# Hi/lo split of half of the gate projection in the fill phase, with clock-warming transposes before the fill

A Trainium2 kernel in raw Bass, reviewed for correctness before it was run.

## The reference

~~~python
import jax, jax.numpy as jnp
from jax import lax
import numpy as np
D_MODEL = 2048
BATCH = 1
SEQ = 512
DEPTH = 1
CHUNK = 64
Q_BLOCK = 128
D_MIX = D_MODEL
FOX_WIDTH = D_MIX // 2
GLA_WIDTH = D_MIX - FOX_WIDTH
FOX_HEAD_DIM = 128
FOX_HEADS = FOX_WIDTH // FOX_HEAD_DIM
GLA_HEADS = 4
GLA_DV = GLA_WIDTH // GLA_HEADS
GLA_DK = GLA_DV // 2
GLA_KEY_WIDTH = GLA_HEADS * GLA_DK
GLA_GATE_RANK = 16
GLA_GATE_TEMP = 16.0
D_FF = 4 * D_MODEL
N_MOD = 6
EPS = 1e-6
IN_SIZES = (FOX_WIDTH, FOX_WIDTH, FOX_WIDTH, FOX_HEADS,
            GLA_KEY_WIDTH, GLA_KEY_WIDTH, GLA_WIDTH, GLA_GATE_RANK, GLA_WIDTH)
IN_OFFSETS = tuple(int(o) for o in np.cumsum(IN_SIZES)[:-1])
D_IN_PROJ = int(sum(IN_SIZES))
kernel_name = "hymba_fox_gla_sandwich_adaln_block"
def rmsnorm(x, g):
    xf = x.astype(jnp.float32)
    y = xf * lax.rsqrt(jnp.mean(xf * xf, axis=-1, keepdims=True) + EPS)
    return (y * g.astype(jnp.float32)).astype(x.dtype)
def head_rmsnorm(x, g):
    xf = x.astype(jnp.float32)
    y = xf * lax.rsqrt(jnp.mean(xf * xf, axis=-1, keepdims=True) + EPS)
    return (y * g.astype(jnp.float32)).astype(x.dtype)
def forgetting_attention(q, k, v, log_f):
    s = q.shape[1]
    scale = FOX_HEAD_DIM ** -0.5
    cum = jnp.transpose(jnp.cumsum(log_f, axis=1), (0, 2, 1))
    neg = jnp.finfo(jnp.float32).min
    outs = []
    for i in range(s // Q_BLOCK):
        q0, q1 = i * Q_BLOCK, (i + 1) * Q_BLOCK
        qb, kb, vb = q[:, q0:q1], k[:, :q1], v[:, :q1]
        logits = jnp.einsum('bqhd,bkhd->bhqk', qb, kb,
                            preferred_element_type=jnp.float32) * scale
        bias = cum[:, :, q0:q1, None] - cum[:, :, None, :q1]
        q_pos = jnp.arange(q0, q1)[:, None]
        k_pos = jnp.arange(q1)[None, :]
        logits = jnp.where(q_pos >= k_pos, logits + bias, neg)
        p = jax.nn.softmax(logits, axis=-1)
        outs.append(jnp.einsum('bhqk,bkhd->bqhd', p.astype(vb.dtype), vb))
    return jnp.concatenate(outs, axis=1)
def gla_chunk_causal(q, k, v, log_a):
    b, s, h, dk = q.shape
    dv = v.shape[-1]
    nc = s // CHUNK
    qc = q.reshape(b, nc, CHUNK, h, dk).astype(jnp.float32) * (dk ** -0.5)
    kc = k.reshape(b, nc, CHUNK, h, dk).astype(jnp.float32)
    vc = v.reshape(b, nc, CHUNK, h, dv).astype(jnp.float32)
    la = log_a.reshape(b, nc, CHUNK, h, dk)
    cum = jnp.cumsum(la, axis=2)
    total = cum[:, :, -1]
    k_dec = kc * jnp.exp(total[:, :, None] - cum)
    u = jnp.einsum('bnchk,bnchv->nbhkv', k_dec, vc)
    decay = jnp.transpose(jnp.exp(total), (1, 0, 2, 3))
    def step(state, inp):
        d_n, u_n = inp
        state = d_n[..., None] * state + u_n
        return state, state
    init = jnp.zeros((b, h, dk, dv), jnp.float32)
    _, states = lax.scan(step, init, (decay, u))
    o = jnp.einsum('bnchk,nbhkv->bnchv', qc, states)
    return o.reshape(b, s, h, dv).astype(v.dtype)
def token_mixer(h, w_in, b_fgate, w_gla_a2, b_gla_a2, g_fox_out, g_gla_out, w_out):
    b, s, _ = h.shape
    proj = h @ w_in
    fq, fk, fv, ff, gq, gk, gv, ga, gr = jnp.split(proj, IN_OFFSETS, axis=-1)
    log_f = jax.nn.log_sigmoid((ff + b_fgate).astype(jnp.float32))
    fox = forgetting_attention(fq.reshape(b, s, FOX_HEADS, FOX_HEAD_DIM),
                               fk.reshape(b, s, FOX_HEADS, FOX_HEAD_DIM),
                               fv.reshape(b, s, FOX_HEADS, FOX_HEAD_DIM), log_f)
    fox = head_rmsnorm(fox, g_fox_out).reshape(b, s, FOX_WIDTH)
    log_a = jax.nn.log_sigmoid((ga @ w_gla_a2 + b_gla_a2).astype(jnp.float32)) / GLA_GATE_TEMP
    gla = gla_chunk_causal(gq.reshape(b, s, GLA_HEADS, GLA_DK),
                           gk.reshape(b, s, GLA_HEADS, GLA_DK),
                           gv.reshape(b, s, GLA_HEADS, GLA_DV),
                           log_a.reshape(b, s, GLA_HEADS, GLA_DK))
    gla = head_rmsnorm(gla, g_gla_out).reshape(b, s, GLA_WIDTH) * jax.nn.silu(gr)
    return jnp.concatenate([fox, gla], axis=-1) @ w_out
def squared_relu_mlp(h, w_mlp_in, w_mlp_out):
    return jnp.square(jax.nn.relu(h @ w_mlp_in)) @ w_mlp_out
def setup_inputs(seed: int = 0) -> dict:
    key = jax.random.key(seed)
    ks = jax.random.split(key, 20)
    nrm = lambda k, shape, s: jax.random.normal(k, shape, jnp.float32) * s
    gain = lambda k, shape: 1.0 + nrm(k, shape, 0.02)
    L = DEPTH
    return {
        "x": nrm(ks[0], (BATCH, SEQ, D_MODEL), 1.0),
        "c": nrm(ks[1], (BATCH, D_MODEL), 1.0),
        "w_ada": nrm(ks[2], (L, D_MODEL, N_MOD * D_MODEL), 0.5 * D_MODEL ** -0.5),
        "b_ada": nrm(ks[3], (L, N_MOD * D_MODEL), 0.02),
        "g_pre_mix": gain(ks[4], (L, D_MODEL)),
        "g_post_mix": gain(ks[5], (L, D_MODEL)),
        "w_in": nrm(ks[6], (L, D_MODEL, D_IN_PROJ), D_MODEL ** -0.5),
        "b_fgate": 2.0 + nrm(ks[7], (L, FOX_HEADS), 0.1),
        "w_gla_a2": nrm(ks[8], (L, GLA_GATE_RANK, GLA_KEY_WIDTH), GLA_GATE_RANK ** -0.5),
        "b_gla_a2": nrm(ks[9], (L, GLA_KEY_WIDTH), 0.02),
        "g_fox_out": gain(ks[10], (L, FOX_HEADS, FOX_HEAD_DIM)),
        "g_gla_out": gain(ks[11], (L, GLA_HEADS, GLA_DV)),
        "w_out": nrm(ks[12], (L, D_MIX, D_MODEL), D_MIX ** -0.5),
        "g_pre_mlp": gain(ks[13], (L, D_MODEL)),
        "g_post_mlp": gain(ks[14], (L, D_MODEL)),
        "w_mlp_in": nrm(ks[15], (L, D_MODEL, D_FF), D_MODEL ** -0.5),
        "w_mlp_out": nrm(ks[16], (L, D_FF, D_MODEL), D_FF ** -0.5),
    }
def reference(x, c, w_ada, b_ada, g_pre_mix, g_post_mix, w_in, b_fgate, w_gla_a2,
              b_gla_a2, g_fox_out, g_gla_out, w_out, g_pre_mlp, g_post_mlp,
              w_mlp_in, w_mlp_out):
    c_act = jax.nn.silu(c)
    for i in range(DEPTH):
        mod = (c_act @ w_ada[i] + b_ada[i])[:, None, :]
        shift_m, scale_m, gate_m, shift_f, scale_f, gate_f = jnp.split(mod, N_MOD, axis=-1)
        h = rmsnorm(x, g_pre_mix[i]) * (1.0 + scale_m) + shift_m
        y = token_mixer(h, w_in[i], b_fgate[i], w_gla_a2[i], b_gla_a2[i],
                        g_fox_out[i], g_gla_out[i], w_out[i])
        x = x + gate_m * rmsnorm(y, g_post_mix[i])
        h = rmsnorm(x, g_pre_mlp[i]) * (1.0 + scale_f) + shift_f
        y = squared_relu_mlp(h, w_mlp_in[i], w_mlp_out[i])
        x = x + gate_f * rmsnorm(y, g_post_mlp[i])
    return x
_drawn_inputs = setup_inputs
def setup_inputs(seed=0):
    import zlib
    import numpy as np
    out = dict(_drawn_inputs(seed))
    spreads = {}
    factors = {'g_pre_mix': 6.624,
     'g_post_mix': 21.421,
     'b_fgate': 6.149,
     'b_gla_a2': 8.0,
     'g_fox_out': 200.0,
     'g_gla_out': 70.855,
     'g_pre_mlp': 84.828,
     'g_post_mlp': 106.097}
    for name, (base, spread) in spreads.items():
        noise = np.random.default_rng([zlib.crc32(name.encode()), seed]).standard_normal(out[name].shape)
        drawn = base * np.exp(spread * noise) if base else spread * noise
        out[name] = __import__('jax').numpy.asarray(drawn.astype(out[name].dtype))
    for name, factor in factors.items():
        out[name] = (out[name] * factor).astype(out[name].dtype)
    return out
~~~

## The kernel before

This version passed the check below.

Parts that the change does not touch are left out, as marked.

~~~python
from contextlib import ExitStack
import numpy as np
import concourse.bass as bass
from concourse import mybir
F32 = mybir.dt.float32
F32R = mybir.dt.float32r
ALU = mybir.AluOpType
ACT = mybir.ActivationFunctionType
AX_X = mybir.AxisListType.X
P = 128
KIB = 1024
def build_block(nc, x, c, w_ada, b_ada, g_pre_mix, g_post_mix, w_in, b_fgate, w_gla_a2, b_gla_a2,
                g_fox_out, g_gla_out, w_out, g_pre_mlp, g_post_mlp, w_mlp_in, w_mlp_out, out):
    _, SEQ, D = x.shape
    KT = D // P
    TB = SEQ // P
    FOX_HEADS, FOX_DIM = g_fox_out.shape[1:]
    GLA_HEADS, GLA_DV = g_gla_out.shape[1:]
    RANK, GLA_KEYS = w_gla_a2.shape[1:]
    GLA_DK = GLA_KEYS // GLA_HEADS
    FOX_WIDTH = FOX_HEADS * FOX_DIM
    GLA_WIDTH = GLA_HEADS * GLA_DV
    D_FF = w_mlp_in.shape[2]
    CHUNK = 64
    NCH = SEQ // CHUNK
    EPS = 1e-6
    GATE_TEMP = 16.0
    MASKED = float(np.finfo(np.float32).min)
    assert FOX_DIM == P and GLA_DK == P and GLA_DV == 2 * P and SEQ == 512 and KT == 16
    FF_COL = 3 * FOX_WIDTH
    GQ_COL = FF_COL + FOX_HEADS
    GK_COL = GQ_COL + GLA_KEYS
    GV_COL = GK_COL + GLA_KEYS
    GA_COL = GV_COL + GLA_WIDTH
    GR_COL = GA_COL + RANK
    TILES = 6
    FOX_GROUPS = FOX_HEADS // 2
    GROUPS = FOX_GROUPS + GLA_HEADS
    QA, QB, KA, KB, VA, VB = range(6)
    GK, GV0, GV1, GR0, GR1, GQ = range(6)
    GLA_TILES = TILES - 1
    MM_G = KT // 2
    MM_O = KT // 4
    CG = D // 512
    FBLK = 512
    FBS = D_FF // FBLK
    HALF = SEQ // 2
    M_OUT = GROUPS * MM_G
    M_MLP = M_OUT + CG * MM_O
    M_END = M_MLP + FBS * MM_O
    GROUP_DMAS = 4
    RAW_OUT = 16 * GROUP_DMAS * (GROUPS * MM_G // 2)
    RAW_MLP = RAW_OUT + 16 * (CG * MM_O // 2)
    SHIFT_M, SCALE_M, GATE_M, SHIFT_F, SCALE_F, GATE_F = [n * D for n in range(6)]
    Q_GF = 1
    S_BLOCKS = KT // 4
    M_BLOCKS = 2 * S_BLOCKS
    F_ITEMS, G_ITEMS = KT // 2, KT // 4
    AM_BLOCK = 17
    F_USED = AM_BLOCK * M_BLOCKS
    G_USED = F_USED + FOX_GROUPS * F_ITEMS
    F_IN = 32 * M_BLOCKS
    G_IN = F_IN + 32 * FOX_GROUPS * F_ITEMS // 2
    F_COL = M_BLOCKS
    G_COL = F_COL + FOX_GROUPS
# ... lines 66 to 72 left out
    with ExitStack() as ctx:
        base = 16512
        R_A = base
        R_B = R_A + 64 * KIB
        R_C = R_B + 32 * KIB
        R_G = R_C + 48 * KIB
        R_T = R_G + 12 * KIB
        R_AD = R_G + 32 * KIB
        R_GG = R_AD + 16 * KIB
        R_K = R_GG + 8 * KIB
# ... lines 83 to 92 left out
        HID_AT = (R_B, R_G)
# ... lines 94 to 100 left out
        v_raw = [at(f"v_raw{s}", [P, 2, 1024], RAW2_AT[s]) for s in range(5)]
        v_op = [at(f"v_op{s}", [P, 2, 1024], R_C + 8 * KIB * (0, 1, 3, 2)[s], F32R) for s in range(4)]
        w_raw = [at(f"w_raw{s}", [P, 2048], R_C + 8 * KIB * s) for s in range(2)]
        w_hi = [at(f"w_hi{s}", [P, 2048], R_C + 8 * KIB * (2 + s), F32R) for s in range(2)]
        w_lo = [at(f"w_lo{s}", [P, 2048], R_C + 8 * KIB * (4 + s), F32R) for s in range(2)]
        m1_hi = [at("m1_hi", [P, 2048], R_AD, F32R), *w_hi]
        m1_lo = [at("m1_lo", [P, 2048], R_AD + 8 * KIB, F32R), *w_lo]
        grp = at("grp", [P, TILES, SEQ], R_G)
        y = at("y", [P, TB, D], R_G)
        am_item = [at(f"am_item{s}", [P, 4, 512], (R_AD, R_AD + 8 * KIB, R_G, R_G + 8 * KIB)[s]) for s in range(4)]
        am_acc = [at(f"am_acc{s}", [P, 512], (R_T + 12 * KIB, R_T + 14 * KIB, R_C + 6 * KIB)[s]) for s in range(3)]
        am_odd = at("am_odd", [P, 512], R_C + 14 * KIB)
        FILL_AT = (R_C + 16 * KIB, R_C + 32 * KIB, R_C + 24 * KIB, R_C + 40 * KIB)
        fill_w = [at(f"fill_w{u}", [P, 2, GLA_HEADS, P], FILL_AT[u // 2] + 4 * KIB * (u % 2)) for u in range(MM_G)]
        fill_hi = [at(f"fill_hi{n}", [P, 2, GLA_HEADS, P], R_GG + 4 * KIB * n, F32R) for n in range(2)]
        fill_lo = [at(f"fill_lo{u}", [P, 2, GLA_HEADS, P], FILL_AT[u // 2] + 4 * KIB * (u % 2), F32R) for u in range(MM_G)]
        gq_item = at("gq_item", [P, 4, GLA_HEADS * P], R_B + 16 * KIB)
        gq_acc = at("gq_acc", [P, GLA_HEADS * P], R_B + 26 * KIB)
        rows_a = at("rows_a", [6 * KT, P], R_G + 16 * KIB)
        rows_c = at("rows_c", [KT, P], R_B)
        rows_b = at("rows_b", [20, P], R_G + 16 * KIB + 512)
        wm_raw = at("wm_raw", [P, KT, 40], R_T + 8 * KIB)
        g_prod = at("g_prod", [P, KT, 40], R_G + 17 * KIB)
        g_sum = at("g_sum", [P, 40], R_T + 11 * KIB)
        g_col = at("g_col", [40, 1], R_T + 11 * KIB + 512)
        f_z = at("f_z", [40, SEQ], R_T + 4 * KIB)
        f_a = at("f_a", [40, SEQ], R_T + 6 * KIB)
        cumb = [at(f"cumb{n}", [P, SEQ], R_T + 2 * KIB * n) for n in range(2)]
        bias = at("bias", [P, SEQ], R_T + 4 * KIB)
        logit = at("logit", [P, SEQ], R_T + 6 * KIB)
        prob = at("prob", [P, SEQ], R_T + 8 * KIB)
        prob_t = at("prob_t", [P, SEQ], R_T + 10 * KIB)
        fv_tok = at("fv_tok", [P, 2, TB, P], R_T + 12 * KIB)
        f_o = at("f_o", [P, P], R_T + 16 * KIB)
        f_junk = at("f_junk", [P, P], R_T + 16 * KIB + 512)
        neg_max, row_max, row_sum, row_inv, f_ms, f_r = [
            at(name, [P, 8], R_T + 17 * KIB + 32 * n) for n, name in enumerate(
                ("neg_max", "row_max", "row_sum", "row_inv", "f_ms", "f_r"))]
        causal = at("causal", [P, P], R_T + 17 * KIB + 256)
# ... lines 140 to 180 left out
        GATE_ROWS = (0, 32, 64)
# ... lines 182 to 198 left out
        pair = [ctx.enter_context(nc.psum_tensor(f"pair{b}", [P, 2, 512], F32)) for b in range(4)]
        bank = [pair[b // 2][:, b % 2, :] for b in range(8)]
        BA, BB = bank[6], bank[7]
        cum_dram = nc.dram_tensor("cum_scratch", (FOX_HEADS, SEQ), F32, kind="Internal").ap()
        x1_dram = nc.dram_tensor("x1_scratch", (SEQ, D), F32, kind="Internal").ap()
        x1_t = x1_dram.rearrange("(t p) d -> p t d", p=P)
        hid_dram = nc.dram_tensor("hid_scratch", (FBS - 2, P, 14, 2 * HALF), F32, kind="Internal").ap()
        def sem(name):
            return ctx.enter_context(nc.semaphore(name))
# ... lines 208 to 239 left out
        C_TR, C_EXP, C_ACT = 1, 2, 3
        rows_steps = sem("rows_steps")
        ROWS_TR, COLS_READY = 1, 2
# ... lines 243 to 251 left out
        FZ_ABS, FZ_LN, CUM_READY, CUMQ_TR, CUMQ_READY = 1, 2, 3, 4, 5
# ... lines 253 to 343 left out
        LAST = FBS - 1
        X, W, Y, Q = range(4)
        UNITS = FBS
        unit_at = [(q, dc, q) for q in range(UNITS // 2 - 2) for dc in range(2)]
        unit_at += [(6, 0, 6), (7, 0, 7), (7, 1, 7), (6, 1, 8)]
        PAIR_OF = [0, 1, 2, 3, 4, 5, 6, 7, 6]
        SETS = len(PAIR_OF)
        U_DC0 = UNITS - 3
        P1, P3, P2, P6, P7, P5, P4 = range(7)
        HID_SLOT = (0, 6, 2, 4, 5, 3, 1)
# ... lines 354 to 363 left out
        ROLE_OF_T = (B12, B22, B11, B21)
# ... lines 365 to 385 left out
            if q == 7:
                return t[:, 14:16, :]
            return t[:, 0:14, :].rearrange("p (l s) n -> p l s n", l=2)[:, :, q, :]
        def blocks_of(q):
            return (FBS - 2, FBS - 1) if q == 0 else (2 * q - 2, 2 * q - 1)
        def psum_of(u, p):
            if p == P2 and u == 0:
                return Q
            return {P1: X, P2: X, P3: W, P6: Y, P5: Y, P7: Q, P4: Q}[p]
        diag = v_sum[:, 0, 0:P]
        def out_psum(cg):
            return pair[(X, W)[cg // 2]][:, cg % 2, :]
        def quarters(dc):
            return y_t1[:, :, dc, :], y_t1[:, :, 2 + dc, :], y_t2[:, :, dc, :], y_t2[:, :, 2 + dc, :]
        PIECES = [(slice(h * HALF, (h + 1) * HALF), k) for h in range(2) for k in range(KT // 2)]
        PIECES += [(slice(0, SEQ), k) for k in range(KT // 2, KT)]
        N_PIECES, SECOND, N_SECOND = len(PIECES), KT // 2, KT
        WARM_X, WARM_SUM = 50, 8
        def items_used(n):
            return AM_BLOCK * (n // 4) + 4 * (n % 4)
        SPLIT_UNITS = (1, 3, 5, 7)
        def gates_read(block):
            return 3 * block + 1
        def fill_read(u):
            return gates_read(u // 2) + 1 + u % 2 if u < MM_G - 1 else FILL_TILE + GLA_HEADS - 1
        FILL_TILE = gates_read(S_BLOCKS - 1) + 2
        am_tail, OUT_DONE = out_done, 16 + 16 * (TB + 1)
        second_in, X1_IN = x1_in[1], (16, 32, 16, 16)
        m1_part, M1_PART = g_ready, 2
        gg_hi_done, GG_HI = fill_halves, 3 * len(SPLIT_UNITS) + 1
        gg_lo_done, GG_LO = fill_w_lo, len(SPLIT_UNITS) + 1
        ada_split, ADA_SPLIT = fill_x_lo, 2 * len(SPLIT_UNITS) + GLA_HEADS
        a2_split, A2_SPLIT = fill_x_lo, 2 * len(SPLIT_UNITS) + 1
        def halves_of(i, part):
            return 3 * i + part + 1
        def tile_count(r, b):
            return r * (TILES - 1) + b + 1
# ... lines 423 to 434 left out
        def _(sp):
# ... lines 436 to 539 left out
            def load_wm(block):
                if block == 0:
                    sp.wait_ge(wm_zero, 2)
                k = slice(4 * block, 4 * block + 4)
                sp.dma_start(wm_raw[:, k, 0:RANK], w_in_t[:, k, GA_COL:GA_COL + RANK]).then_inc(fill_in[block], 16)
                sp.dma_start(wm_raw[:, k, 32:32 + FOX_HEADS], w_in_t[:, k, FF_COL:FF_COL + FOX_HEADS])\
                    .then_inc(fill_in[block], 16)
# ... lines 547 to 558 left out
            FOX_AFTER = {18: (0,), 20: (1,), 23: (2,), 25: (3,), 28: (4,), 30: (5, 6), 31: (7,)}
# ... lines 560 to 568 left out
            F_AT = {0: (0,), 1: (1,), 2: (2, 3), 4: (4,), 5: (5,), 6: (6,), 7: (7,)}
            G_AT = {0: 0, 1: 1, 4: 2, 5: 3}
# ... lines 571 to 689 left out
        def _(pe):
            def split_mm(dst, a, b, start, stop, onto=False):
                pe.matmul(dst, a[0], b[0], start=start, stop=False, skip_group_check=onto)
                pe.matmul(dst, a[0], b[1], start=False, stop=False, skip_group_check=onto)
# ... lines 694 to 736 left out
            def ada_rows(q, dst):
                pe.wait_ge(ada_split, q + ADA_SPLIT)
                pe.matmul(dst[:, 0:2 * P], ones[:, :].bitcast(F32R), acc_hi[:, :], start=True, stop=False)
                pe.matmul(dst[:, 0:2 * P], ones[:, :].bitcast(F32R), acc_lo[:, :], start=False, stop=True).then_inc(ada_sum, 1)
            def fox_value(f, half):
                if half == 0:
# ... lines 743 to 786 left out
            def fox_out_transpose(f, j):
                pe.wait_ge(fox_norm, 8 * f + j + 1)
                return pe.transpose(BB[:, P:2 * P], f_o[:, :], ident[:, :])
            def gla_slot(s, h, last_head=False):
                if s == 0:
                    pe.wait_ge(ev_act, 3 * (h + FOX_GROUPS) + 3)
# ... lines 793 to 841 left out
            pe.wait_ge(c_in, 16)
            pe.transpose(BB[:, 0:KT], rows_c[:, :], ident[0:KT, 0:KT]).then_inc(c_steps, 1)
            pe.wait_ge(rows_in, 16 * 9)
            pe.transpose(bank[5][:, 0:6 * KT], rows_a[:, :], ident[0:6 * KT, 0:6 * KT])
            pe.transpose(bank[5][:, 128:148], rows_b[:, :], ident[0:20, 0:20]).then_inc(rows_steps, 1)
            def keep_clock(n, unread):
                for _ in range(n):
                    pe.transpose(unread[:, 0:P], ident[:, :], ident[:, :])
            keep_clock(WARM_X, BA)
            for k in range(KT):
                if k == 0:
                    pe.wait_ge(xn_ready, TB)
                    pe.wait_ge(rows_steps, COLS_READY)
                if k >= TILES:
                    pe.wait_ge(xt_act, k - TILES + 1)
                for t in range(TB):
                    last = pe.transpose(bank[k % TILES][:, t * P:t * P + P], x_raw[:, t, k * P:k * P + P], ident[:, :])
                last.then_inc(x_tr, 1)
            def sum_columns(block):
                pe.wait_ge(am_used, items_used(4 * block + 4))
                if block:
                    pe.wait_ge(am_col, block)
                for j in range(4):
                    col = block // S_BLOCKS * 4 + j
                    last = pe.matmul(BA[:, col:col + 1], am_acc[block % 3][:, j * P:j * P + P], ones[:, 0:1],
                                     start=True, stop=True)
                last.then_inc(am_sum, 1)
            keep_clock(WARM_SUM, BA)
            sum_columns(0)
            pe.wait_ge(xt_act, KT)
            FILL_SUMS = {3: 1, 7: 2, 11: 3, 14: S_BLOCKS}
            def fill_unit(u):
                split = u in SPLIT_UNITS
                if split:
                    i = SPLIT_UNITS.index(u)
                    pe.wait_ge(fill_w_lo, i + 1)
                for k in (2 * u, 2 * u + 1):
                    if k in FILL_SUMS:
                        sum_columns(FILL_SUMS[k])
                    if split:
                        pe.wait_ge(fill_x_lo, 2 * i + k % 2 + 1)
                    for h in range(GLA_HEADS):
                        if split:
                            last = split_mm(bank[h][:, :], (fill_hi[i % 2][:, k % 2, h, :], fill_lo[u][:, k % 2, h, :]),
                                            (in_hi[:, k, :], in_lo[:, k, :]), k == 0, k == KT - 1)
                        else:
                            last = pe.matmul(bank[h][:, :], fill_w[u][:, k % 2, h, :], in_tmp[:, k, :],
                                             start=(k == 0), stop=(k == KT - 1))
                        if k == KT - 1:
                            last.then_inc(fill_used, 1)
                if u < MM_G - 1:
                    last.then_inc(fill_used, 1)
            for block in range(S_BLOCKS):
                pe.wait_ge(fill_in[block], 64 if block else 48)
                for k in range(4 * block, 4 * block + 4):
                    pe.wait_ge(fill_tmp, k + 1)
                    last = pe.matmul(BB[0:40, :], wm_raw[:, k, :], in_tmp[:, k, :], start=(k == 0), stop=(k == KT - 1))
                last.then_inc(fill_used, 1)
                fill_unit(2 * block)
                fill_unit(2 * block + 1)
            FOX_SUMS = {6: S_BLOCKS + 1, 14: S_BLOCKS + 2, 22: S_BLOCKS + 3}
            def start_slot(s):
                if s in FOX_SUMS:
                    sum_columns(FOX_SUMS[s])
                if s == 28:
                    pe.wait_ge(g_ready, 1)
                    pe.matmul(BA[0:40, 8:9], g_sum[:, :], ones[:, 0:1], start=True, stop=True).then_inc(misc_sum, 1)
            group_steps(0, True, start_slot, TILES)
            def fox_slots(f, gates=False):
                def slot(s):
                    fox_slot(s, f)
                    if s == 27 and gates:
                        pe.wait_ge(fox_max, 8 * f + 8)
                        query_columns()
                    if s == 30:
# ... lines 917 to 949 left out
            TRANSPOSES_AT = {0: (2, 3), 1: (4, 5), 2: (6,), 3: (7,), 6: (8,), 7: (9, 10)}
# ... lines 951 to 1087 left out
            for cg in range(CG):
                pe.matmul(out_psum(cg), ident[:, :], x1_row[:, cg // 2, cg % 2 * 512:cg % 2 * 512 + 512],
                          start=True, stop=False)
                if cg == 0:
                    pe.wait_ge(o_diag, 1)
                pe.matmul(out_psum(cg), diag, y_t1[:, 1, cg, :], start=False, stop=True).then_inc(o_pe, 1)
        @block.scalar
        def _(act):
            def split_hi(m, arrived, n, view=whole_view):
                act.wait_ge(w_in_s[n], arrived)
                act.wait_ge(w_used, m - 1)
                act.activation(view(w_hi[n]), view(w_raw[n]), ACT.Copy).then_inc(hi_done, 1)
            def split_hi_mlp(j):
                act.wait_ge(w_in_s[j % 2], arrived_mlp(j // MM_O, j % MM_O))
                if j == 0:
                    act.wait_ge(am_used, G_USED + GLA_HEADS * G_ITEMS)
                else:
                    act.wait_ge(w_used, M_MLP + j - (1 if j > 2 else 2))
                act.activation(m1_hi[m1_slot(j)][:, :], w_raw[j % 2][:, :], ACT.Copy).then_inc(hi_done, 1)
            def next_hi_group(r, mm, last, view):
                if mm + 1 < MM_G or not last:
# ... lines 1109 to 1114 left out
            def evict_gla(r):
                for b in range(0, GLA_TILES, 2):
                    if b < GLA_TILES - 1:
                        act.wait_ge(tile_sum, gla_tile_count(r, b))
                    else:
                        act.wait_ge(w_used, r * MM_G + MM_G)
                    act.activation(grp[:, b, :], bank[b][:, :], ACT.Copy).then_inc(ev_act, 1)
            def ada_times_c(q, half):
                if half == 0:
# ... lines 1124 to 1137 left out
            def fox_slot(s, f):
# ... lines 1139 to 1158 left out
                if s % 3 == 0 and 6 <= s <= 27:
# ... lines 1160 to 1162 left out
                    if j:
                        act.wait_ge(fox_pv, 9 * f + j)
                    act.activation(prob_t[:, 0:n], BB[:, 0:n], ACT.Copy).then_inc(fox_p_tok, 1)
            def fox_bias(f, j):
                i, head = j % TB, 2 * f + j // TB
# ... lines 1168 to 1171 left out
            def gla_slot(s, h):
# ... lines 1173 to 1175 left out
                if s in (2, 4):
                    half = s // 2 - 1
                    act.wait_ge(gla_v_tr, 2 * h + s // 2)
                    act.activation(gv_tok[:, :, half * P:half * P + P],
                                   BB[:, :].rearrange("p (t d) -> p t d", t=TB), ACT.Copy).then_inc(gla_v_tok, 1)
                if s == 2:
                    act.drain()
# ... lines 1183 to 1199 left out
            def gate_hi(h):
                act.wait_ge(am_used, h * G_ITEMS + (G_USED + G_ITEMS))
                act.wait_ge(am_sum, h + G_COL)
                act.activation(gg_hi[:, :], gg[:, bass.ds(h * 512, 512)], ACT.Copy).then_inc(gg_hi_done, 1)
            def as_rows(dst, src):
                act.dma_start(dst, src.rearrange("o (k p) -> (o k) p", p=P)).then_inc(rows_in, 16)
# ... lines 1206 to 1212 left out
            act.wait_ge(c_steps, C_TR)
            act.activation(c_act[:, :], BB[:, 0:KT], ACT.Exp, scale=-1.0).then_inc(c_steps, 1)
            act.wait_ge(c_steps, C_ACT)
            def scale_x(t):
                act.wait_ge(x_rstd, t + 1)
                act.activation(x_raw[:, t, :], x_raw[:, t, :], ACT.Copy, scale=rstd[:, t:t + 1]).then_inc(xn_ready, 1)
            for t in range(TB):
                act.wait_ge(x_in[t], 16)
# ... lines 1221 to 1225 left out
            for k in range(KT):
                act.wait_ge(x_tr, k + 1)
                act.activation(xn_t[:, k, :], bank[k % TILES][:, :], ACT.Copy).then_inc(xt_act, 1)
            def fill_operand(k):
                act.wait_ge(am_col, k // 4 + 1)
                act.activation(in_tmp[:, k, :], xn_t[:, k, :], ACT.Copy, scale=mod_a[:, k:k + 1]).then_inc(fill_tmp, 1)
            def first_hi(m):
                act.wait_ge(w_in_s[m], arrived_group(0, m))
                act.wait_ge(fill_used, fill_read(4 * m + 1))
                act.activation(group_view(w_hi[m]), group_view(w_raw[m]), ACT.Copy).then_inc(hi_done, 1)
            def modulate(k):
                act.wait_ge(am_col, S_BLOCKS + k // 4 + 1)
                act.wait_ge(fill_used, fill_read(k // 2))
                act.activation(in_tmp[:, k, :], xn_t[:, k, :], ACT.Identity, scale=mod_a[:, k:k + 1],
                               bias=mod_b[:, k:k + 1]).then_inc(mod_tmp, 1)
                act.wait_ge(mod_tmp, k + 1)
                act.activation(in_hi[:, k, :], in_tmp[:, k, :], ACT.Copy).then_inc(mod_hi, 1)
            def park(h):
                act.wait_ge(fill_used, FILL_TILE + h)
                act.activation(gg[:, h * 512:h * 512 + 512], bank[h][:, :], ACT.Copy).then_inc(fill_park, 1)
            def fill_w_hi(u):
                i = SPLIT_UNITS.index(u)
                if u == 1:
                    act.wait_ge(second_in, 16)
                else:
                    act.wait_ge(fill_in[u // 2], 64)
                if i > 1:
                    act.wait_ge(fill_used, fill_read(SPLIT_UNITS[i - 2]))
                act.activation(fill_hi[i % 2][:, :, :, :], fill_w[u][:, :, :, :], ACT.Copy).then_inc(fill_halves, 1)
            def fill_x_hi(k):
                act.wait_ge(fill_tmp, k + 1)
                act.activation(in_hi[:, k, :], in_tmp[:, k, :], ACT.Copy).then_inc(fill_halves, 1)
            for block in range(S_BLOCKS):
                units = [u for u in SPLIT_UNITS if u // 2 == block]
                fill_w_hi(units[0])
                for k in range(4 * block, 4 * block + 4):
                    fill_operand(k)
                for u in units:
                    if u != units[0]:
                        fill_w_hi(u)
                    fill_x_hi(2 * u)
                    fill_x_hi(2 * u + 1)
            first_hi(0)
            first_hi(1)
            modulate(0)
            park(0)
            modulate(1)
# ... lines 1273 to 1290 left out
            def cat_half(k):
                if k < 12:
# ... lines 1293 to 1295 left out
                    if k >= FOX_HEADS:
                        act.wait_ge(gla_cat, k + 1 - FOX_HEADS)
                act.activation(in_hi[:, k, :], cat[:, k, :], ACT.Copy).then_inc(cat_hi, 1)
            CAT_AT = {4 * (k // 2 + 1) + 2 + k % 2 if k < 8 else 20 + k: k for k in range(12)}
            def group(r, work, view, last=False):
                for s in range(4 * MM_G):
                    work(s)
# ... lines 1303 to 1312 left out
            evict_gla(FOX_GROUPS)
            def gla_group(h, last=False):
                def work(s):
                    gla_slot(s, h)
# ... lines 1317 to 1368 left out
            def modulated_hi(n):
                cols, k = PIECES[n]
                act.wait_ge(mod_tmp, KT + n + 1)
                act.activation(in_hi[:, k, cols], in_tmp[:, k, cols], ACT.Copy).then_inc(mod_hi, 1)
            def first_piece(n):
                modulate_first(n)
# ... lines 1375 to 1404 left out
            def hidden(b):
# ... lines 1406 to 1422 left out
                act.wait_ge(h_sq, 4 * b + 4)
                act.activation(hr[:, 0:3, :], hf[:, 7:10, :], ACT.Copy).then_inc(h_hi, 1)
                if b == LAST:
                    split_operand(3)
                act.wait_ge(h_comb, b + 1)
                act.activation(hr[:, 3:7, :], hf[:, 10:14, :], ACT.Copy).then_inc(h_hi, 1)
            def hid_tile(hf, t):
                first = 6 + 2 * (t // 2)
# ... lines 1431 to 1464 left out
            def first_copy(p, quarter, done):
                act.wait_ge(v_used, product_end(p))
                act.activation(quarters(0)[quarter], pair[psum_of(0, p)][:, :, :], ACT.Copy).then_inc(done, 1)
            FIRST_COPY = {6: (P1, 0, ev_x), 7: (P3, 1, ev_w), 11: (P6, 2, ev_y), 13: (P7, 3, ev_q)}
            def square_out(k):
# ... lines 1470 to 1479 left out
            SQUARES = []
# ... lines 1481 to 1487 left out
            def split_operand(i):
# ... lines 1489 to 1495 left out
                else:
                    act.wait_ge(w_used, M_END - 3 + i)
                act.activation(v_op[i % 4][:, 0, :], raw_of(u, p)[:, h, :], ACT.Copy).then_inc(v_hi, 1)
            for i in range(3):
                split_operand(i)
# ... lines 1501 to 1511 left out
            for cg in range(CG):
                act.wait_ge(o_pe, cg + 1)
                act.activation(v_raw[raw_at[UNITS][ROLE_OF_T[3]]][:, cg // 2, cg % 2 * 512:cg % 2 * 512 + 512],
                               out_psum(cg), ACT.Copy).then_inc(o_row, 1)
        @block.vector
        def _(dve):
# ... lines 1518 to 1522 left out
            def split_lo_mlp(j):
# ... lines 1524 to 1526 left out
                dve.tensor_tensor(m1_lo[m1_slot(j)][:, :], w_raw[j % 2][:, :], m1_hi[m1_slot(j)][:, :].bitcast(F32),
                                  ALU.subtract).then_inc(lo_done, 1)
            def evict_fox(r, tiles):
                for b in tiles:
# ... lines 1531 to 1612 left out
            def gate_lo(h, hi):
                part = bass.ds(h * 512, 512)
                dve.tensor_tensor(gg_lo[:, part], gg[:, part], hi[:, :].bitcast(F32), ALU.subtract).then_inc(gg_lo_done, 1)
            def g_rows(h, src, rows):
                dve.wait_ge(am_sum, h + (G_COL + 1))
# ... lines 1618 to 1629 left out
            F_AT = {s: divmod(n, 2) for n, s in enumerate((0, 1, 2, 4, 5, 8, 10, 11, 13, 14, 16, 17, 20, 22, 23, 26))}
            G_AT = {s: divmod(n, 2) for n, s in enumerate((2, 5, 9, 11, 15, 17, 19, 23))}
            GQ_AT = {7: 0, 15: 1, 19: 2, 25: 3}
            def fox_slot(s, f, gates=False):
                if s % 3 == 0 and 3 <= s <= 24:
                    j = s // 3 - 1
# ... lines 1636 to 1648 left out
                if s % 3 == 1 and 7 <= s <= 28:
# ... lines 1650 to 1654 left out
                    if j:
                        fox_store(f, j - 1)
                    dve.tensor_scalar(f_o[:, :], BB[:, 0:P], row_inv[:, j:j + 1], None, ALU.mult).then_inc(fox_out, 1)
                    dve.drain()
                    dve.tensor_tensor_reduce(f_junk[:, :], f_o[:, :], f_o[:, :], 1.0 / FOX_DIM, EPS, ALU.mult, ALU.add,
# ... lines 1660 to 1681 left out
            SIG_AT, SIG_MUL = (14, 21), 22
            def gla_slot(s, h, rows=None):
# ... lines 1684 to 1689 left out
                if s == 3:
# ... lines 1691 to 1696 left out
                    dve.tensor_tensor(g_dif[:, :, :], g_cum[:, :, CHUNK - 1:CHUNK].to_broadcast([P, NCH, CHUNK]),
                                      g_cum[:, :, :], ALU.subtract).then_inc(gla_cum, 1)
                if s == 6:
                    dve.wait_ge(gla_decay, h + 1)
# ... lines 1701 to 1757 left out
            dve.drain()
            dve.tensor_tensor(c_act[:, :], c_act[:, :], BB[:, 0:KT], ALU.mult).then_inc(c_steps, 1)
            dve.drain()
            def add_am(n):
# ... lines 1762 to 1780 left out
            def scale_x(t):
                dve.wait_ge(x_rstd, t + 1)
                dve.tensor_scalar(x_raw[:, t, :], x_raw[:, t, :], rstd[:, t:t + 1], None, ALU.mult).then_inc(xn_ready, 1)
            scale_x(0)
            dve.wait_ge(rows_steps, ROWS_TR)
            dve.tensor_copy(cols_a[:, :], bank[5][:, 0:6 * KT])
            dve.tensor_copy(cols_b[:, :], bank[5][:, 128:148])
            dve.drain()
            for col in (C_SCM, C_SCF):
                last = dve.tensor_scalar(cols_a[:, col:col + KT], cols_a[:, col:col + KT], 1.0, None, ALU.add)
            last.then_inc(rows_steps, 1)
            def modulated_lo(k):
                dve.wait_ge(mod_hi, k + 1)
                dve.tensor_tensor(in_lo[:, k, :], in_tmp[:, k, :], in_hi[:, k, :].bitcast(F32),
                                  ALU.subtract).then_inc(mod_lo, 1)
            def fill_weights_lo(u):
                i = SPLIT_UNITS.index(u)
                dve.wait_ge(fill_halves, halves_of(i, 0))
                dve.tensor_tensor(fill_lo[u][:, :, :, :], fill_w[u][:, :, :, :], fill_hi[i % 2][:, :, :, :].bitcast(F32),
                                  ALU.subtract).then_inc(fill_w_lo, 1)
            def fill_pair_lo(u):
                i = SPLIT_UNITS.index(u)
                dve.wait_ge(fill_used, gates_read(u // 2))
                for j in range(2):
                    k = 2 * u + j
                    dve.wait_ge(fill_halves, halves_of(i, 1 + j))
                    dve.tensor_tensor(in_lo[:, k, :], in_tmp[:, k, :], in_hi[:, k, :].bitcast(F32),
                                      ALU.subtract).then_inc(fill_x_lo, 1)
            def first_lo(m):
                dve.wait_ge(hi_done, m + 1)
                dve.wait_ge(fill_used, fill_read(4 * m + 3))
                dve.tensor_tensor(group_view(w_lo[m]), group_view(w_raw[m]), group_view(w_hi[m]).bitcast(F32),
                                  ALU.subtract).then_inc(lo_done, 1)
            def mod_columns(block):
                k0 = block % S_BLOCKS * 4
                k = slice(k0, k0 + 4)
                def col(first):
                    return cols_a[:, first + k0:first + k0 + 4]
                dve.wait_ge(am_sum, block + 1)
                if block < S_BLOCKS:
                    dve.tensor_tensor(mod_a[:, k], BA[:, 0:4], col(C_SCM), ALU.add)
# ... lines 1822 to 1911 left out
            def cat_half(k):
                dve.wait_ge(cat_hi, k + 1)
                dve.tensor_tensor(in_lo[:, k, :], cat[:, k, :], in_hi[:, k, :].bitcast(F32),
                                  ALU.subtract).then_inc(cat_lo, 1)
            CAT_AT = {4 * (k // 2 + 1) + 2 + k % 2 if k < 8 else 20 + k: k for k in range(12)}
            LAST_LO = 22
            def group(r, work, view, last=False):
                for s in range(4 * MM_G):
                    if last and s == LAST_LO:
# ... lines 1921 to 1931 left out
            fox_end(FOX_GROUPS - 1, lambda r, tiles: evict_gla(r, 0, tiles))
            def gla_group(h, last=False):
                group(h + (FOX_GROUPS + 1), lambda s: gla_slot(s, h, ag_bc), gla_view, last)
                if last:
# ... lines 1936 to 1991 left out
            def piece_lo(n):
                cols, k = PIECES[n]
                dve.wait_ge(mod_hi, KT + n + 1)
                dve.tensor_tensor(in_lo[:, k, cols], in_tmp[:, k, cols], in_hi[:, k, cols].bitcast(F32),
                                  ALU.subtract).then_inc(mod_lo, 1)
            ALL, LEFT, RIGHT = slice(0, D), slice(0, D // 2), slice(D // 2, D)
            for t in range(2):
# ... lines 1999 to 2002 left out
            def second_unit(part):
# ... lines 2004 to 2006 left out
                dve.tensor_tensor(m1_lo[m1_slot(1)][:, half], w_raw[1][:, half], m1_hi[m1_slot(1)][:, half].bitcast(F32),
                                  ALU.subtract).then_inc((m1_part, lo_done)[part], 1)
            scale_x1(0)
            scale_x1(1)
# ... lines 2011 to 2053 left out
            def hidden(b):
# ... lines 2055 to 2060 left out
                dve.drain()
                dve.tensor_tensor(hf[:, 13, :], hf[:, 9, :], hf[:, 11, :], ALU.subtract).then_inc(h_comb, 1)
                dve.wait_ge(h_comb, b + 1)
                for part, (a, z) in enumerate(((0, 3), (3, 7))):
                    dve.wait_ge(h_hi, 2 * b + part + 1)
                    dve.tensor_tensor(hr[:, 7 + a:7 + z, :], hf[:, 7 + a:7 + z, :], hr[:, a:z, :].bitcast(F32),
                                      ALU.subtract).then_inc(h_lo, 1)
                    if b == LAST and part == 0:
                        split_operand(3)
# ... lines 2070 to 2089 left out
            def split_operand(i):
# ... lines 2091 to 2093 left out
                dve.tensor_tensor(v_op[i % 4][:, 1, :], raw_of(u, p)[:, h, :],
                                  v_op[i % 4][:, 0, :].bitcast(F32), ALU.subtract).then_inc(v_lo, 1)
            def b12_sums(u, third):
                q = raw_at[u]
                if third:
# ... lines 2099 to 2101 left out
                    dve.tensor_tensor(v_raw[q[B12]][:, :, :], v_raw[q[B22]][:, :, :], v_raw[q[B12]][:, :, :],
                                      ALU.subtract).then_inc(t_dve, 1)
                else:
                    done, count = raw_arrived(u, B12)
                    dve.wait_ge(done, count)
                    dve.wait_ge(v_lo, product_end(7 * u + P1))
                    dve.tensor_tensor(v_raw[q[B11]][:, :, :], v_raw[q[B11]][:, :, :], v_raw[q[B12]][:, :, :],
                                      ALU.subtract).then_inc(t_dve, 1)
            def seam_b12(h, third=False):
                q = raw_at[0]
                b11, b12, b22 = [v_raw[q[role]][:, h, :] for role in (B11, B12, B22)]
# ... lines 2113 to 2126 left out
            def add_product(n):
# ... lines 2128 to 2139 left out
                if p == P2 and u == 0:
                    dve.wait_ge(ev_x, 1)
                    add(c11, False).then_inc(ev_x, 1)
                    dve.wait_ge(ev_x, 2)
                    dve.sem_inc(ev_q, 1)
# ... lines 2145 to 2152 left out
                elif p == P5:
                    dve.wait_ge(ev_w, u + 1)
                    dve.wait_ge(ev_q, 2 * u + 2)
                    if u == UNITS - 1:
                        add(c12, False).then_inc(ev_w, 1)
                    else:
                        add(c12, False)
                    add(c22, False).then_inc(ev_y, 1)
                elif u < UNITS - 1:
                    add(c21, False).then_inc(ev_q, 1)
                else:
                    for tt in range(2):
                        dve.tensor_tensor(c21[:, tt, :], src[:, tt, :], c21[:, tt, :], ALU.add).then_inc(ev_q, 1)
            evicted = 0
            for i in range(len(halves)):
# ... lines 2168 to 2183 left out
                if i == 10:
                    b21 = v_raw[raw_at[0][B21]][:, :, :]
                    dve.wait_ge(v_lo, product_end(P2))
                    dve.tensor_tensor(b21, b21, v_sum[:, :, :], ALU.subtract).then_inc(t_pool, 1)
                while i - 4 >= product_end(evicted) - 1:
                    if evicted != P2:
# ... lines 2190 to 2226 left out
            dve.wait_ge(o_rstd, 1)
            dve.tensor_scalar(diag, ident[:, :], rstd[:, 3:4], None, ALU.mult).then_inc(o_diag, 1)
            out_row(2, 1)
            add_product(7 * UNITS - 1)
# ... lines 2231 to 2239 left out
        def _(pool):
# ... lines 2241 to 2253 left out
            pool.affine_select(out=ident[:, :], in_=ident[:, :], compare_op=ALU.not_equal, fill=1.0,
                               base=0, pattern=[[-1, P]], channel_multiplier=1).then_inc(consts, 1)
            pool.memset(wm_raw[:, :, :], 0.0).then_inc(wm_zero, 1)
            pool.memset(b_fg[:, :], 0.0).then_inc(wm_zero, 1)
            pool.memset(a2h[:, :], 0.0)
# ... lines 2259 to 2342 left out
_INS = ["x", "c", "w_ada", "b_ada", "g_pre_mix", "g_post_mix", "w_in", "b_fgate", "w_gla_a2", "b_gla_a2",
        "g_fox_out", "g_gla_out", "w_out", "g_pre_mlp", "g_post_mlp", "w_mlp_in", "w_mlp_out"]
def kernel(**inputs):
# ... lines 2346 to 2349 left out
    for name in _INS:
        a = np.ascontiguousarray(inputs[name])
        arrays[f"in_{name}"] = a
        args.append(nc.dram_tensor(f"in_{name}", a.shape, mybir.dt.from_np(a.dtype), kind="ExternalInput").ap())
    shape = inputs["x"].shape
    args.append(nc.dram_tensor("out", shape, F32, kind="ExternalOutput").ap())
# ... lines 2356 to 2359 left out
~~~

## The change

The gate projection (`wm_raw` against `in_tmp`, accumulated in `BB[0:40, :]`) ran wholly as fp32 matmuls. For the k-tiles of the split fill units the operand halves `in_hi` and `in_lo` already exist, so the change splits the matching gate weights into `wm_hi` and `wm_lo` and runs those k-tiles as float32r products inside `fill_unit`. The fp32 gate matmuls keep only the first two k-tiles of each block, and the vector engine no longer has to wait for them before it writes `in_lo`. Ten extra transposes into `BB` are meant to keep the PE clock up before the fill starts.

~~~diff
--- before.py
+++ after.py
@@ -115,8 +115,10 @@
         fill_hi = [at(f"fill_hi{n}", [P, 2, GLA_HEADS, P], R_GG + 4 * KIB * n, F32R) for n in range(2)]
         fill_lo = [at(f"fill_lo{u}", [P, 2, GLA_HEADS, P], FILL_AT[u // 2] + 4 * KIB * (u % 2), F32R) for u in range(MM_G)]
         gq_item = at("gq_item", [P, 4, GLA_HEADS * P], R_B + 16 * KIB)
         gq_acc = at("gq_acc", [P, GLA_HEADS * P], R_B + 26 * KIB)
+        wm_hi = [at(f"wm_hi{n}", [P, 2, 40], R_T + 16 * KIB + 640 * n, F32R) for n in range(2)]
+        wm_lo = [at(f"wm_lo{n}", [P, 2, 40], R_T + 16 * KIB + 640 * n + 320, F32R) for n in range(2)]
         rows_a = at("rows_a", [6 * KT, P], R_G + 16 * KIB)
         rows_c = at("rows_c", [KT, P], R_B)
         rows_b = at("rows_b", [20, P], R_G + 16 * KIB + 512)
         wm_raw = at("wm_raw", [P, KT, 40], R_T + 8 * KIB)
@@ -400,8 +402,9 @@
         PIECES = [(slice(h * HALF, (h + 1) * HALF), k) for h in range(2) for k in range(KT // 2)]
         PIECES += [(slice(0, SEQ), k) for k in range(KT // 2, KT)]
         N_PIECES, SECOND, N_SECOND = len(PIECES), KT // 2, KT
         WARM_X, WARM_SUM = 50, 8
+        WARM_FILL = 10
         def items_used(n):
             return AM_BLOCK * (n // 4) + 4 * (n % 4)
         SPLIT_UNITS = (1, 3, 5, 7)
         def gates_read(block):
@@ -867,8 +870,10 @@
                                      start=True, stop=True)
                 last.then_inc(am_sum, 1)
             keep_clock(WARM_SUM, BA)
             sum_columns(0)
+            for _ in range(WARM_FILL):
+                pe.transpose(BB[:, 0:P], ident[:, :], ident[:, :])
             pe.wait_ge(xt_act, KT)
             FILL_SUMS = {3: 1, 7: 2, 11: 3, 14: S_BLOCKS}
             def fill_unit(u):
                 split = u in SPLIT_UNITS
@@ -879,8 +884,10 @@
                     if k in FILL_SUMS:
                         sum_columns(FILL_SUMS[k])
                     if split:
                         pe.wait_ge(fill_x_lo, 2 * i + k % 2 + 1)
+                        split_mm(BB[0:40, :], (wm_hi[i % 2][:, k % 2, :], wm_lo[i % 2][:, k % 2, :]),
+                                 (in_hi[:, k, :], in_lo[:, k, :]), False, k == KT - 1)
                     for h in range(GLA_HEADS):
                         if split:
                             last = split_mm(bank[h][:, :], (fill_hi[i % 2][:, k % 2, h, :], fill_lo[u][:, k % 2, h, :]),
                                             (in_hi[:, k, :], in_lo[:, k, :]), k == 0, k == KT - 1)
@@ -892,11 +899,11 @@
                 if u < MM_G - 1:
                     last.then_inc(fill_used, 1)
             for block in range(S_BLOCKS):
                 pe.wait_ge(fill_in[block], 64 if block else 48)
-                for k in range(4 * block, 4 * block + 4):
+                for k in range(4 * block, 4 * block + 2):
                     pe.wait_ge(fill_tmp, k + 1)
-                    last = pe.matmul(BB[0:40, :], wm_raw[:, k, :], in_tmp[:, k, :], start=(k == 0), stop=(k == KT - 1))
+                    last = pe.matmul(BB[0:40, :], wm_raw[:, k, :], in_tmp[:, k, :], start=(k == 0), stop=False)
                 last.then_inc(fill_used, 1)
                 fill_unit(2 * block)
                 fill_unit(2 * block + 1)
             FOX_SUMS = {6: S_BLOCKS + 1, 14: S_BLOCKS + 2, 22: S_BLOCKS + 3}
@@ -1250,8 +1257,9 @@
                 else:
                     act.wait_ge(fill_in[u // 2], 64)
                 if i > 1:
                     act.wait_ge(fill_used, fill_read(SPLIT_UNITS[i - 2]))
+                act.activation(wm_hi[i % 2][:, :, :], wm_raw[:, 2 * u:2 * u + 2, :], ACT.Copy)
                 act.activation(fill_hi[i % 2][:, :, :, :], fill_w[u][:, :, :, :], ACT.Copy).then_inc(fill_halves, 1)
             def fill_x_hi(k):
                 act.wait_ge(fill_tmp, k + 1)
                 act.activation(in_hi[:, k, :], in_tmp[:, k, :], ACT.Copy).then_inc(fill_halves, 1)
@@ -1795,13 +1803,14 @@
                                   ALU.subtract).then_inc(mod_lo, 1)
             def fill_weights_lo(u):
                 i = SPLIT_UNITS.index(u)
                 dve.wait_ge(fill_halves, halves_of(i, 0))
+                dve.tensor_tensor(wm_lo[i % 2][:, :, :], wm_raw[:, 2 * u:2 * u + 2, :], wm_hi[i % 2][:, :, :].bitcast(F32),
+                                  ALU.subtract)
                 dve.tensor_tensor(fill_lo[u][:, :, :, :], fill_w[u][:, :, :, :], fill_hi[i % 2][:, :, :, :].bitcast(F32),
                                   ALU.subtract).then_inc(fill_w_lo, 1)
             def fill_pair_lo(u):
                 i = SPLIT_UNITS.index(u)
-                dve.wait_ge(fill_used, gates_read(u // 2))
                 for j in range(2):
                     k = 2 * u + j
                     dve.wait_ge(fill_halves, halves_of(i, 1 + j))
                     dve.tensor_tensor(in_lo[:, k, :], in_tmp[:, k, :], in_hi[:, k, :].bitcast(F32),
~~~

## The check

The check is the build for the chip, then a run in the instruction-level simulator with its race detector on. The run must end, and the outputs must be finite and agree with the reference within bounds. The ways it can end:

A. it passes
B. a data race: two accesses to the same memory (SBUF, PSUM or DRAM) that nothing orders, a PSUM bank conflict among them
C. a semaphore race: a wait that different increments can meet, or an increment or clear that is not ordered with a wait and can change what the wait sees
D. deadlock or hang: instructions wait on each other for ever, whether the build finds the cycle, the simulator stops, or the run times out
E. NaN or inf turns up in an output or on the way
F. wrong values: finite, but they differ from the reference by more than the check allows
G. a read of memory that was never written or still holds another tile's data, or an access out of bounds
H. the build refuses the kernel: no space, an operand or instruction that the hardware rules do not allow, or a check of the builder such as low-precision accumulation
I. the chip stops the program with an error

## The review, before the run

**1. `wm_raw` into `wm_hi`, the least trusted place.** `load_wm(block)` fills `wm_raw[:, 4*block:4*block+4, ...]` with two DMAs that increment `fill_in[block]`, 32 in all. Before the change the fill phase read `wm_raw` only on PE, behind `pe.wait_ge(fill_in[block], 64 if block else 48)`. The change adds a ScalarE reader in `fill_w_hi`: `act.activation(wm_hi[i % 2][:, :, :], wm_raw[:, 2 * u:2 * u + 2, :], ACT.Copy)`.

- For u = 3, 5, 7 the wait above it is `act.wait_ge(fill_in[u // 2], 64)`. That is the full count, two wm DMAs plus two weight units, so these reads are ordered.
- For u = 1 the wait is `act.wait_ge(second_in, 16)`, where `second_in` is `x1_in[1]`. That semaphore covers only the weights of unit 1. This explains why PE waits for 48 in block 0: 32 for wm and 16 for unit 0.
- So the read of `wm_raw[:, 2:4, :]` has no wait on the two DMAs that write it.
- `fill_w_hi(1)` is the first call in the block loop, before any `fill_operand`. The visible ScalarE waits ahead of it (`c_steps`, `x_in`, `x_rstd`, `x_tr`) do not derive from `fill_in[0]`, and PE waits on `fill_in[0]` only later.
- Even if both DMAs are on one queue, the Trainium skill's DMA page says that completion is not FIFO per issuing engine.
- The new VectorE read in `fill_weights_lo(1)` has the same gap, since it waits only on `fill_halves`, which descends from that ScalarE instruction.

**2. `wm_hi`/`wm_lo` reuse.** There are two slots over four units. For i = 2, ScalarE waits `fill_read(1)` = 1+1+1 = 3, reached by the last matmul of unit 1. For i = 3 it waits `fill_read(3)` = 6. VectorE follows through `fill_halves`. PE reads both after `fill_w_lo >= i + 1`. The copy without an increment is followed in order by one that has it. Safe.

**3. Placement.** Each tile is 320 bytes. The four cover R_T+16K to R_T+17K+256, ending exactly where `causal` starts and just past `am_acc[1]`, which ends at R_T+16K. They overlap `f_o`, `f_junk` and the `neg_max` family, which the fox slots write after later PE results. Safe as far as shown.

**4. Dropped `fill_used` wait in `fill_pair_lo`.** It protected `in_tmp` of the block from being overwritten through `in_lo`, presumably the same bytes. The fp32 gate matmuls now read k = 4b and 4b+1, while `fill_pair_lo` writes 4b+2 and 4b+3. ScalarE's read of those is behind `halves_of(i, 1 + j)`. Safe under that layout.

**5. `fill_used` counts.** There is still one increment for gates, one per unit, and four in unit 7: 10, 11, then 12 to 15. `FILL_TILE` = 12 still holds. The gate sum now ends in unit 7 instead of at count 10. A reader of `BB` that waited for `gates_read(3)` alone would be early. The result needs `g_col`, whose PE sum comes after the fill, so the reader is probably ordered. Its code is not shown.

**6. `BB`.** The warm transposes follow `sum_columns(0)`. PE has by then waited for `rows_steps` and `xn_ready`, which VectorE raises after its read of `BB` for `c_act`. The k = 0 matmul starts with `start=True`. The split products use start=False, with stop at k = 15. Safe.

**7. Numerics, bounds and hangs.** Columns 16 to 31 of `wm_raw` come from the memset. Three-product hi/lo splits are already used for the main tiles, and mixed fp32/float32r accumulation exists in `bank[h]`. No new wait was added, so a new cycle is unlikely.

The block-0 read in point 1 is not closed by any visible line. Data may well have landed in practice, but nothing orders the two accesses.

Chances: A 0.13, B 0.76, C 0.02, D 0.02, E 0.01, F 0.03, G 0.01, H 0.02, I 0.00.

Forecast: B.

## The result

The version failed with a data race.

~~~text
RaceCondition: Single-core race (core 0)
READ(wm_raw_119) without proper synchronization with prior op WRITE(wm_raw_119) that updates fill_in0 to 16, but this READ only waited on fill_in0 >= 0. The prior op is SDMA packets on HWDGE queue of SP (qSPDynamicHW) engines 0,1,2,3,4,5,6,7,8,9,10,11,12,13,14,15 (#14 on engine 0).
Prior Instruction I-206 :  SP DMACopy wait:S[wm_zero]>=2 out=[dt.float32@wm_raw_119_set:[[640, 128], [40, 4], [1, 16]]] in=[dt.float32@in_w_in_set+5128:[[6168, 128], [789504, 4], [1, 16]]] queue=qSPDynamicHW mode=Copy oob_is_err=True cce_op=AluOpType.bypass single_packet=False ant_dge_precooked=True  update:S[fill_in0]+=16
Current Instruction I-12085 : ACT Activation wait:S[x1_in1]>=16 out=[dt.float32r@wm_hi0_112_set:[[80, 128], [1, 80]]] in=[dt.float32@wm_raw_119_set+80:[[640, 128], [1, 80]], 0, 1, 0] func=ActivationFunctionType.Copy 
~~~

## The repair

A later version passed the same check. Against the failing version:

~~~diff
--- before.py
+++ after.py
@@ -1252,31 +1252,34 @@
                 act.activation(gg[:, h * 512:h * 512 + 512], bank[h][:, :], ACT.Copy).then_inc(fill_park, 1)
             def fill_w_hi(u):
                 i = SPLIT_UNITS.index(u)
                 if u == 1:
                     act.wait_ge(second_in, 16)
                 else:
                     act.wait_ge(fill_in[u // 2], 64)
                 if i > 1:
                     act.wait_ge(fill_used, fill_read(SPLIT_UNITS[i - 2]))
-                act.activation(wm_hi[i % 2][:, :, :], wm_raw[:, 2 * u:2 * u + 2, :], ACT.Copy)
                 act.activation(fill_hi[i % 2][:, :, :, :], fill_w[u][:, :, :, :], ACT.Copy).then_inc(fill_halves, 1)
+            def gate_weights_hi(u):
+                act.wait_ge(fill_in[u // 2], 64 if u > 1 else 48)
+                act.activation(wm_hi[SPLIT_UNITS.index(u) % 2][:, :, :], wm_raw[:, 2 * u:2 * u + 2, :], ACT.Copy)
             def fill_x_hi(k):
                 act.wait_ge(fill_tmp, k + 1)
                 act.activation(in_hi[:, k, :], in_tmp[:, k, :], ACT.Copy).then_inc(fill_halves, 1)
             for block in range(S_BLOCKS):
                 units = [u for u in SPLIT_UNITS if u // 2 == block]
                 fill_w_hi(units[0])
                 for k in range(4 * block, 4 * block + 4):
                     fill_operand(k)
                 for u in units:
                     if u != units[0]:
                         fill_w_hi(u)
+                    gate_weights_hi(u)
                     fill_x_hi(2 * u)
                     fill_x_hi(2 * u + 1)
             first_hi(0)
             first_hi(1)
             modulate(0)
             park(0)
             modulate(1)
             for h in range(1, GLA_HEADS):
                 park(h)
@@ -1798,27 +1801,28 @@
                 last = dve.tensor_scalar(cols_a[:, col:col + KT], cols_a[:, col:col + KT], 1.0, None, ALU.add)
             last.then_inc(rows_steps, 1)
             def modulated_lo(k):
                 dve.wait_ge(mod_hi, k + 1)
                 dve.tensor_tensor(in_lo[:, k, :], in_tmp[:, k, :], in_hi[:, k, :].bitcast(F32),
                                   ALU.subtract).then_inc(mod_lo, 1)
             def fill_weights_lo(u):
                 i = SPLIT_UNITS.index(u)
                 dve.wait_ge(fill_halves, halves_of(i, 0))
-                dve.tensor_tensor(wm_lo[i % 2][:, :, :], wm_raw[:, 2 * u:2 * u + 2, :], wm_hi[i % 2][:, :, :].bitcast(F32),
-                                  ALU.subtract)
                 dve.tensor_tensor(fill_lo[u][:, :, :, :], fill_w[u][:, :, :, :], fill_hi[i % 2][:, :, :, :].bitcast(F32),
                                   ALU.subtract).then_inc(fill_w_lo, 1)
             def fill_pair_lo(u):
                 i = SPLIT_UNITS.index(u)
                 for j in range(2):
                     k = 2 * u + j
                     dve.wait_ge(fill_halves, halves_of(i, 1 + j))
+                    if j == 0:
+                        dve.tensor_tensor(wm_lo[i % 2][:, :, :], wm_raw[:, 2 * u:2 * u + 2, :],
+                                          wm_hi[i % 2][:, :, :].bitcast(F32), ALU.subtract)
                     dve.tensor_tensor(in_lo[:, k, :], in_tmp[:, k, :], in_hi[:, k, :].bitcast(F32),
                                       ALU.subtract).then_inc(fill_x_lo, 1)
             def first_lo(m):
                 dve.wait_ge(hi_done, m + 1)
                 dve.wait_ge(fill_used, fill_read(4 * m + 3))
                 dve.tensor_tensor(group_view(w_lo[m]), group_view(w_raw[m]), group_view(w_hi[m]).bitcast(F32),
                                   ALU.subtract).then_inc(lo_done, 1)
             def mod_columns(block):
                 k0 = block % S_BLOCKS * 4
~~~

## Which parts matter

Each of these was run through the same check:

- only the part of the repair at lines 1261 to 1263 (from `act.activation(wm_hi[i % 2][:, :, :], wm_raw[:, 2 * u:2 * u + 2, :], A`) of the failing version: read memory that it had not written, or went out of bounds ("RuntimeError: Attempt to read data for sbuf tensor wm_hi0_112 (id: 69) accessed memory that's uninitialized")
- only the part of the repair at lines 1807 to 1808 (from `dve.tensor_tensor(wm_lo[i % 2][:, :, :], wm_raw[:, 2 * u:2 * u + 2, :]`) of the failing version: failed with a data race, as before
- only the part of the repair at lines 1816 to 1816 (from `dve.tensor_tensor(in_lo[:, k, :], in_tmp[:, k, :], in_hi[:, k, :].bitc`) of the failing version: failed with a data race, as before
- the repair without its part at lines 1274 to 1274 (from `fill_x_hi(2 * u)`) of the failing version: read memory that it had not written, or went out of bounds ("RuntimeError: Attempt to read data for sbuf tensor wm_hi0_112 (id: 69) accessed memory that's uninitialized")
- the repair without its part at lines 1807 to 1808 (from `dve.tensor_tensor(wm_lo[i % 2][:, :, :], wm_raw[:, 2 * u:2 * u + 2, :]`) of the failing version: read memory that it had not written, or went out of bounds ("RuntimeError: Attempt to read data for sbuf tensor wm_hi0_112 (id: 69) accessed memory that's uninitialized")
- the repair without its part at lines 1816 to 1816 (from `dve.tensor_tensor(in_lo[:, k, :], in_tmp[:, k, :], in_hi[:, k, :].bitc`) of the failing version: read memory that it had not written, or went out of bounds ("RuntimeError: Attempt to read data for sbuf tensor wm_lo0_114 (id: 71) accessed memory that's uninitialized")

## Why

**The fault.** `fill_w_hi(u)` gained a ScalarE read of `wm_raw`: `act.activation(wm_hi[i % 2][:, :, :], wm_raw[:, 2 * u:2 * u + 2, :], ACT.Copy)`. For u = 1 the only wait above it is `act.wait_ge(second_in, 16)`, and `second_in` is `x1_in[1]`. The rows read, k = 2 and 3, are written by the two DMAs of `load_wm(0)`, which increment `fill_in[0]`.

The message matches that call.
- The read starts at `wm_raw_119_set+80` and takes 80 elements per partition: 2 × 40 in, 2 × 40 long, so k = 2 and 3, which is u = 1.
- The destination is `wm_hi0`, since u = 1 has i = 0. Unit 5 also uses slot 0, but would start at element 400.
- The write reported has 4 rows of 16 columns from element 0. That is the `wm_raw[:, k, 0:RANK]` DMA of block 0.
- "only waited on fill_in0 >= 0" means that ScalarE had no ordering on that semaphore, directly or through another engine.

PE waits for `fill_in[0]` to reach 48 later on, but nothing printed carries that back to ScalarE before this read. For u = 3, 5 and 7 the wait is `act.wait_ge(fill_in[u // 2], 64)`, so these reads are ordered. VectorE's new read in `fill_weights_lo(1)` waited only on `fill_halves`, and by the code it inherits the same gap. The message names one race, so that one is not shown.

**The repair.** `gate_weights_hi(u)` holds the copy behind `act.wait_ge(fill_in[u // 2], 64 if u > 1 else 48)`. In block 0 the 48 is the count that PE already used. Two gate DMAs make 32. The remaining 16 is read as unit 0's weights, whose load is left out. This is a cure: the read now comes after the completion it depends on.

The remaining edits follow from moving the copy. `fill_w_hi` raises `fill_halves` to 3i+1, and the copy now comes after it. The subtraction that makes `wm_lo` must therefore wait for 3i+2, raised by `fill_x_hi(2 * u)`, which ScalarE issues after the copy. That is the j = 0 wait in `fill_pair_lo`. PE then reads both halves behind `fill_x_lo` at 2i+1, which is raised after the subtraction.

**The part runs agree.**
- The new function without its call, whether as the first part alone or as the repair without line 1274, leaves `wm_hi0_112` unwritten.
- Leaving the old subtraction in `fill_weights_lo` reads `wm_hi0_112` before the moved copy writes it.
- Without the new subtraction, `wm_lo0_114` is never written.
- Either VectorE part alone leaves the race as before.

So in this arrangement every part is needed (the repair without lines 1261 to 1263 was not run, but its call would name a function that is not defined), and by the printed code it is the wait that addresses the cause.

The warming transposes, the split products in `BB`, the shorter fp32 gate loop and the dropped `fill_used` wait are not in the repair's diff. They are no part of this fault.

**Not settled.** No run moved the copy without the wait, or added the wait without the move. A smaller repair may be `act.wait_ge(fill_in[0], 48)` before the copy in `fill_w_hi` for u = 1 (not run). It would also hold back the `fill_hi` copy and the block's `fill_operand` calls. Whether that costs time is not shown.

## On a chip

It could do harm: if ScalarE ran before the gate DMAs landed, `wm_hi[0]` would take zeros from the memset or partly landed weights. If VectorE also read early, weights would be missing or wrong in the gate sum. This rests on the code and on the Trainium skill's DMA page, by which the ordering a kernel has is the DMA's own completion semaphore at its full count; how the timing falls on a chip is not shown.

## The review in hindsight

The review was right in both cause and letter. The deciding step was to take the new read of `wm_raw` through each unit separately. It set `act.wait_ge(second_in, 16)` for u = 1 against `act.wait_ge(fill_in[u // 2], 64)` for the others, and then asked which semaphore the DMAs of `load_wm` increment. It also saw that VectorE's read inherits the gap, and why PE waits for 48 in block 0.

There is one small omission. Point 7 treats the memset columns 16 to 31 only as a question of defined values. The u = 1 read covers those columns too. The forecast does not depend on it.

## What to carry to other kernels

When an engine gains a read of a buffer that only another engine read before, find the semaphore its DMAs increment and check that the new reader is ordered, by its own wait or through another engine's, after the count that covers all of those DMAs. A wait the previous reader makes does not by itself cover the new one. Where a helper picks its wait by a branch, check every branch: here three units waited on the right semaphore and one on the semaphore of a different load. When a producer is moved later to gain a wait, move its consumers to a count raised after it; the two runs that moved the copy but left out one of the VectorE edits read unwritten memory.
